# A change to a kernel

A Trainium2 kernel in raw Bass. Each change is traced through the code before it is run; then its result is given, and at the end why.

## The inputs

From the reference program:

~~~python
D_MODEL = 1024
BATCH = 1
SEQ = 256
DEPTH = 1
DEC_BATCH = 1
DEC_SEQ = 256
PAST_LEN = 128
PLE_DIM = 256
EPS = 1e-6
CONV_K = 4
SSD_HEADS = 16
SSD_HEAD_DIM = 64
SSD_INNER = SSD_HEADS * SSD_HEAD_DIM
SSD_GROUPS = 4
SSD_STATE = 128
SSD_XBC = SSD_INNER + 2 * SSD_GROUPS * SSD_STATE
SSD_CHUNK = 128
GDN_HEADS = 8
GDN_HEAD_DIM = 128
GDN_INNER = GDN_HEADS * GDN_HEAD_DIM
GDN_CHUNK = 64
PEER_HEADS = 8
PEER_KEYS = 128
PEER_EXPERTS = PEER_KEYS * PEER_KEYS
PEER_QDIM = 256
PEER_TOPK = 16
PEER_BLOCK = 128
IN_SIZES = (SSD_INNER, SSD_XBC, 2 * SSD_HEADS, 3 * GDN_INNER, GDN_INNER, 2 * GDN_HEADS, 2 * GDN_HEADS, D_MODEL, D_MODEL)
IN_COLS = sum(IN_SIZES)
IN_SPLITS = tuple(int(s) for s in np.cumsum(IN_SIZES)[:-1])
kernel_name = 'hybrid_bissd_bigdn_peer_encoder'
~~~

The reference program's inputs, by name, type and shape:

~~~text
x_prompt: float32 [1, 256, 1024]
x_sample: float32 [1, 256, 1024]
p_prompt: float32 [1, 1, 256, 256]
p_sample: float32 [1, 1, 256, 256]
norm_mix: float32 [1, 1024]
w_in: float32 [1, 1024, 9280]
ssd_conv_w: float32 [1, 4, 2048]
ssd_conv_b: float32 [1, 2048]
ssd_a_log: float32 [1, 2, 16]
ssd_dt_bias: float32 [1, 2, 16]
ssd_d: float32 [1, 16]
ssd_norm: float32 [1, 1024]
w_ssd_out: float32 [1, 1024, 1024]
gdn_conv_w: float32 [1, 4, 3072]
gdn_a_log: float32 [1, 2, 8]
gdn_dt_bias: float32 [1, 2, 8]
gdn_norm: float32 [1, 128]
w_gdn_out: float32 [1, 1024, 1024]
w_out: float32 [1, 1024, 1024]
norm_ffn: float32 [1, 1024]
peer_query: float32 [1, 1024, 2048]
peer_keys: float32 [1, 8, 2, 128, 128]
expert_u: float32 [1, 16384, 1024]
expert_v: float32 [1, 16384, 1024]
norm_ple: float32 [1, 1024]
w_ple_gate: float32 [1, 1024, 1024]
w_ple_proj: float32 [1, 256, 1024]
norm_final: float32 [1024]
~~~

## The kernel

This version passes the check below. Parts that the changes do not touch are left out, as marked.

~~~python
import collections
import numpy as np
import concourse.bass as bass
from concourse import mybir
from concourse.alu_op_type import AluOpType as ALU
ACT = mybir.ActivationFunctionType
AX = mybir.AxisListType
F32 = mybir.dt.float32
F32R = mybir.dt.float32r
U32 = mybir.dt.uint32
P = 128
SEQS = 2
L = 256
T = SEQS * L
TT = T // P
# ... lines 16 to 29 left out
DENSE = 3
TD = DENSE * P
PICK = T // P - DENSE
# ... lines 33 to 74 left out
    def take(self, name, shape, dt=F32):
        size = 4 * int(np.prod(shape[1:]))
        size += -size % 32
        assert self.at + size <= self.end, (name, self.at + size - self.end)
        t = self.nc.alloc_sbuf_tensor_at(f"{name}_sb", shape, dt, offset=self.at)
        self.at += size
        return t
def bits32(x):
    return x.bitcast(F32)
# ... lines 84 to 86 left out
AT_XT, AT_OG, AT_CH, AT_WORK, AT_END = 57.25, 73.25, 89.25, 169.25, 222.5
# ... lines 88 to 93 left out
def build(nc, ins, outs):
# ... lines 95 to 100 left out
    def region(start, end):
        return Region(nc, base + int(start * KB), base + int(end * KB))
    m.sem, m.region = sem, region
    m.held = {e.engine: nc.alloc_semaphore(name=n) for e, n in ((nc.scalar, "act_passed_a_wait"), (nc.gpsimd, "pool_passed_a_wait"), (nc.vector, "dve_passed_a_wait"))}
    r = region(0, AT_XT)
# ... lines 106 to 113 left out
    m.nh = r.take("n_high", [P, KT, T], F32R)
    m.nl = r.take("n_low", [P, KT, T], F32R)
# ... lines 116 to 118 left out
    m.ps = nc.alloc_psum_tensor("ps", [P, 8, CW], F32)
    m.gate_pre = nc.dram_tensor("gate_pre", (SIDE, P, T), F32, kind="Internal").ap()
# ... lines 121 to 142 left out
class NormT:
    def __init__(self, nc, m, region, tag, col):
        self.nc, self.m, self.col = nc, m, col
        self.xs = region.take(f"{tag}_scaled", [P, TT, D])
# ... lines 147 to 149 left out
    def act(self, act, ready=lambda tt: None, between=lambda: None):
        m = self.m
        for tt in range(TT):
            ready(tt)
            act.activation(self.xs[:, tt, :], m.h[:, tt, :], ACT.Square,
# ... lines 155 to 158 left out
        for kt in range(KT):
            act.wait_ge(self.turned, kt + 1)
            act.activation(m.nh[:, kt, :], m.ps[:, kt, :], ACT.Copy,
                           scale=m.colp[:, self.col + kt:self.col + kt + 1]).then_inc(self.high_done, 1)
    def dve(self, dve):
# ... lines 164 to 171 left out
        for kt in range(KT):
            dve.wait_ge(self.high_done, kt + 1)
            dve.scalar_tensor_tensor(m.nl[:, kt, :], m.ps[:, kt, :], m.colp[:, self.col + kt:self.col + kt + 1],
                                     bits32(m.nh[:, kt, :]), ALU.mult, ALU.subtract).then_inc(self.out_done, 1)
    def pe(self, pe):
        m = self.m
        for tt in range(TT):
            pe.wait_ge(self.scaled, tt + 1)
            for kt in range(KT):
                last = pe.transpose(m.ps[:, kt, tt * P:(tt + 1) * P], self.xs[:, tt, kt * P:(kt + 1) * P], sq(m, "eye"))
                if tt == TT - 1:
                    last.then_inc(self.turned, 1)
class NormTiles(NormT):
    def act(self, act, ready=lambda tt: None, between=lambda: None):
        m = self.m
        def squares(tt):
            ready(tt)
            act.activation(self.xs[:, tt, :], m.h[:, tt, :], ACT.Square,
                           accum_out=m.stat[:, 0, tt:tt + 1]).then_inc(self.sq_done, 1)
        def root(tt):
            act.wait_ge(self.ms_done, tt + 1)
            act.activation(m.stat[:, 2, tt:tt + 1], m.stat[:, 1, tt:tt + 1], ACT.Sqrt).then_inc(self.root_done, 1)
        squares(0)
        for tt in range(1, TT):
            squares(tt)
            root(tt - 1)
        root(TT - 1)
        between()
        for kt in range(KT):
            act.wait_ge(self.turned, kt + 1)
            act.activation(m.nh[:, kt, :], m.ps[:, kt, :], ACT.Copy,
                           scale=m.colp[:, self.col + kt:self.col + kt + 1]).then_inc(self.high_done, 1)
    def dve(self, dve, ready=lambda: None):
        m, st = self.m, Steps(dve, self.vec)
        def mean(tt):
            dve.wait_ge(self.sq_done, tt + 1)
            dve.tensor_scalar(m.stat[:, 1, tt:tt + 1], m.stat[:, 0, tt:tt + 1], 1.0 / D, EPS, ALU.mult, ALU.add).then_inc(self.ms_done, 1)
        def scale(tt):
            dve.wait_ge(self.root_done, tt + 1)
            st.done(dve.reciprocal(m.stat[:, 0, tt:tt + 1], m.stat[:, 2, tt:tt + 1]))
            dve.tensor_scalar(self.xs[:, tt, :], m.h[:, tt, :], m.stat[:, 0, tt:tt + 1], None,
                              ALU.mult).then_inc(self.scaled, 1)
        mean(0)
        for tt in range(1, TT):
            mean(tt)
            scale(tt - 1)
        scale(TT - 1)
        ready()
        for kt in range(KT):
            dve.wait_ge(self.high_done, kt + 1)
            dve.scalar_tensor_tensor(m.nl[:, kt, :], m.ps[:, kt, :], m.colp[:, self.col + kt:self.col + kt + 1],
                                     bits32(m.nh[:, kt, :]), ALU.mult, ALU.subtract).then_inc(self.out_done, 1)
def mixer_stages(nc, m):
    m.xt = m.region(AT_XT, AT_OG).take("ssd_tokens", [P, TT, D])
    at = lambda tile, name, dt: m.region(AT_CH + 2 * tile, AT_CH + 2 * tile + 8).take(f"first_{name}", [P, KT // 2, CW], dt)
    m.first_w, m.first_low, m.first_high = at(CH_K, "weights", F32), at(CH_K, "low", F32R), at(CH_Q, "high", F32R)
    m.og = m.region(AT_OG, AT_CH).take("gdn_tokens", [P, TT, D])
    m.ch = m.region(AT_CH, AT_WORK).take("channels", [P, N_CONV, T])
    r = m.region(AT_END - 4.25, AT_END)
    m.small = r.take("small", [P, TT, 64])
    m.decay = r.take("decay", [P, TT, 48])
    m.edk = r.take("gdn_decays", [P, 4, TT, 16])
    m.ned = r.take("gdn_neg_decay", [P, 2, TT, 16])
    for stage in (project_stage, ssd_stage, gdn_stage):
        stage(nc, m)
        end_stage(nc, m)
def log1p_coeffs():
    return [1.0 / (2 * n + 1) for n in range(0, 10)]
CH_X, CH_K, CH_V, CH_Q, CH_B, CH_C = 0, 8, 16, 24, 32, 36
def project_stage(nc, m):
    m.vt = m.ch[:, CH_X:CH_X + 8, :].rearrange("p (t a) n -> p t (a n)", t=TT)
    m.kt = m.ch[:, CH_V:CH_V + 8, :].rearrange("p (t a) n -> p t (a n)", t=TT)
    norm = NormTiles(nc, m, m.region(AT_CH, AT_WORK), "mix_norm", COL_MIX)
    x_in = [m.sem(f"tokens{tt}_loaded") for tt in range(TT)]
# ... lines 246 to 252 stand in the diff
    FIRST = (CH_K, CH_Q)
    NORMS_AT = [c + NH + LAG for c in FIRST]
    SPREAD_AT = [t + 3 for t in NORMS_AT]
    DECAYS_AT = NORMS_AT[0] + 1
    small_r, w_r, split_r = m.region(AT_XT, AT_OG), m.region(AT_OG, AT_CH), m.region(AT_WORK, AT_END - 4.25)
    w = w_r.take("w_slots", [P, 2, KT, CC])
    tmp = small_r.take("small_tmp", [P, 5, TT, 48])
    ws = small_r.take("w_small", [P, KT, 64])
# ... lines 261 to 268 stand in the diff
    norms_h, norms_l = (split_r.take(f"norms_{x}", [P, T], F32R) for x in ("high", "low"))
    strip = split_r.take("column_strip", [P, NH - 1 + P + 25], F32R)
    rows = split_r.take("row_selectors", [P, NH, P], F32R)
    w_in = [m.sem(f"w_slot{j}_loaded") for j in range(2)]
    part_in = [m.sem(f"w_first{h}_loaded") for h in range(2)]
    part_high, part_low = m.sem("w_first_high_done"), m.sem("w_first_low_done")
    ws_in, small_high, small_low = m.sem("w_small_loaded"), m.sem("w_small_high"), m.sem("w_small_low")
    high, low = m.sem("w_high_done"), m.sem("w_low_done")
    prod, taps0, conv, active = m.sem("channels_product"), m.sem("centre_tap"), m.sem("other_taps"), m.sem("channels_active")
    dve_s, gate_steps, act_small, dve_small = (m.sem(x) for x in ("conv_dve_steps", "small_dve_steps", "small_act", "small_dve"))
    exped, gate_out = m.sem("small_exps"), m.sem("gdn_decay_products")
    small_prod, small_out = m.sem("small_product"), m.sem("small_copied")
    small_staged, small_turned = m.sem("small_staged"), m.sem("small_turned")
    squared, summed, rooted, inverted, spread, scaled = (
        m.sem(x) for x in ("qk_squared", "qk_summed", "qk_rooted", "qk_inverted", "qk_spread", "qk_scaled"))
    split_h, split_l = m.sem("norms_high_done"), m.sem("norms_low_done")
    squared_h, squared_l = m.sem("qk_squares_high"), m.sem("qk_squares_low")
    made, zeroed = m.sem("selectors_made"), m.sem("strip_zeroed")
    turned, copied = m.sem("turned"), [m.sem(f"turned_copied_{x}") for x in ("act", "dve")]
    par = m.colp[:, COL_CONV:COL_MIX].rearrange("p (c k) -> p c k", k=5)
    HALF = KT // 2
    def laid(t):
        return t if t < CH_K else t + 16 if t < CH_V else t + 16 if t < CH_Q else t - 8 if t < CH_B else t - 24
    def tap(t, k):
        return par[:, laid(t), k:k + 1]
    def weights_of(c):
        return m.ins["w_conv"][laid(2 * c) // 2].rearrange("p (k n) -> p k n", n=CC)
    def turns_behind(t):
        for n, first in enumerate((CH_X + 6, CH_V + 6, CH_V + 14)):
            if first <= t < first + 8:
                return [8 * n + t - first]
        return []
    def turn(g):
        n, r = divmod(g, 8)
        half, tt = divmod(r, TT)
        return (CH_X, CH_V, CH_K)[n], (m.xt, m.vt, m.kt)[n], half, tt
    def head_of(t):
        for n, c in enumerate(FIRST):
            if c <= t < c + NH:
                return n * NH + t - c
        return None
    def spreads_behind(t):
        if SPREAD_AT[0] <= t < SPREAD_AT[0] + NH:
            return [t - SPREAD_AT[0]]
        k = 2 * (t - SPREAD_AT[1])
        return [NH + n for n in (k, k + 1) if 0 <= n < NH] if t < N_CONV else [NH + n for n in range(max(k, 0), NH)]
    def spread_bank(n):
        return 5 if n < NH else 4 + n % 2
    with nc.Block() as block:
        @block.sync
        def _(sp):
            def tokens(tt):
                x = m.ins["x_prompt"] if tt < TS else m.ins["x_sample"]
                sp.dma_start(m.h[:, tt, :], x[0, (tt % TS) * P:(tt % TS + 1) * P, :]).then_inc(x_in[tt], 16)
            def load(c):
                sp.dma_start(w[:, c % 2, :, :], weights_of(c)).then_inc(w_in[c % 2], 16)
            sq_src = m.ins["squares"].rearrange("p (n c) -> p n c", c=P)
            tokens(0)
            tokens(1)
            sp.dma_start(m.sq[:, 0, :], sq_src[:, 0, :]).then_inc(eye_in, 16)
            sp.dma_start(m.colp[:, :], m.ins["column_params"]).then_inc(col_in, 16)
            tokens(2)
            tokens(3)
            for h in range(2):
                ks = slice(h * HALF, (h + 1) * HALF)
                sp.dma_start(w[:, 0, ks, :], weights_of(0)[:, ks, :]).then_inc(part_in[h], 16)
            sp.dma_start(ws[:, :, :], m.ins["w_small"].rearrange("p (k n) -> p k n", n=64)).then_inc(ws_in, 16)
            load(1)
            sp.dma_start(m.rowp[:, :], m.ins["row_params"].broadcast_to([P, ROWS])).then_inc(const_in, 16)
            sp.dma_start(m.sq[:, 1:len(SQUARES), :], sq_src[:, 1:len(SQUARES), :]).then_inc(const_in, 16)
            sp.wait_ge(part_low, 2)
            load(2)
            for c in range(3, CHUNKS):
                sp.wait_ge(low, c - 2)
                load(c)
        @block.gpsimd
        def _(pool):
            pool.memset(m.eps[:, :], EPS)
            pool.memset(bits32(strip[:, :]), 0.0).then_inc(zeroed, 1)
            pool.wait_ge(zeroed, 1)
            pool.memset(bits32(strip[:, NH - 1:NH]), 1.0).then_inc(made, 1)
            for h in range(2):
                ks = slice(h * HALF, (h + 1) * HALF)
                pool.wait_ge(part_high, h + 1)
                pool.tensor_tensor(wl[:, 0, ks, :], w[:, 0, ks, :], bits32(wh[:, 0, ks, :]), ALU.subtract).then_inc(part_low, 1)
            pool.wait_ge(small_high, 1)
            pool.tensor_tensor(wsl[:, :, :], ws[:, :, :], bits32(wsh[:, :, :]), ALU.subtract).then_inc(small_low, 1)
            for c in range(1, CHUNKS):
                pool.wait_ge(high, c)
                pool.tensor_tensor(wl[:, c % 2, :, :], w[:, c % 2, :, :], bits32(wh[:, c % 2, :, :]), ALU.subtract).then_inc(low, 1)
# ... lines 359 to 362 left out
        def _(pe):
            def tile_product(t, ready=lambda k: None):
# ... lines 365 to 368 left out
                if t >= BANKS:
                    pe.wait_ge(conv, t - BANKS + 1)
                products(pe, m.ps[:, t % BANKS, :], [(wh[:, j, k, f], wl[:, j, k, f]) for k in range(KT)],
# ... lines 372 to 374 left out
                if k % HALF == 0:
                    pe.wait_ge(part_low, k // HALF + 1)
            def spreads(t):
                for n in spreads_behind(t):
                    if n == 0:
                        pe.wait_ge(made, 2)
                        pe.wait_ge(act_small, 1)
                    if n % NH == 0:
                        pe.wait_ge(split_l, n // NH + 1)
                    if n >= 1:
                        pe.wait_ge(scaled, n if n <= NH else n - 1)
                    for last, part in enumerate((norms_h, norms_l)):
                        ins = pe.matmul(m.ps[:, spread_bank(n), :], rows[:, n % NH, :], part[:, :], start=last == 0, stop=last == 1)
                    ins.then_inc(spread, 1)
            pe.wait_ge(eye_in, 16)
            norm.pe(pe)
            for t in range(N_CONV):
                tile_product(t, first if t == 0 else lambda k: None)
                if t == 1:
                    pe.wait_ge(small_low, 1)
                    products(pe, m.ps[0:64, 6, :], [(wsh[:, k, :], wsl[:, k, :]) for k in range(KT)],
                             [(m.nh[:, k, :], m.nl[:, k, :]) for k in range(KT)]).then_inc(small_prod, 1)
                if t == 2:
                    pe.wait_ge(small_staged, 1)
                    for tt in range(TT):
                        last = pe.transpose(m.ps[:, 7, tt * 64:(tt + 1) * 64], small_t[:, tt * P:(tt + 1) * P], sq(m, "eye")[0:64, 0:64])
                    last.then_inc(small_turned, 1)
                k = head_of(t - LAG)
                if k is not None:
                    if k == 0:
                        pe.wait_ge(made, 1)
                    if k == NH:
                        pe.wait_ge(rooted, 1)
                    pe.wait_ge(squared_l, k + 1)
                    j = k % NH
                    column = strip[:, NH - 1 - j:NH - 1 - j + P]
                    pe.matmul(m.ps[:, 4, :], column, s2_high[:, k % SQUARED, :], start=j == 0, stop=False)
                    pe.matmul(m.ps[:, 4, :], column, s2_low[:, k % SQUARED, :], start=False, stop=j == NH - 1).then_inc(summed, 1)
                if t == DECAYS_AT:
                    pe.wait_ge(const_in, 32)
                    pe.wait_ge(dve_small, 1)
                    g = m.decay[:, :, 32:48]
                    for n, mask in enumerate(("le", "ge", "gt", "lt")):
                        last = pe.matmul(m.ps[:, 5, n * 64:(n + 1) * 64], sq(m, mask), g, start=True, stop=True)
                    last.then_inc(gate_out, 1)
                spreads(t)
                for g in turns_behind(t):
                    base, _, half, tt = turn(g)
                    if base == CH_K:
                        pe.wait_ge(scaled, 4 * half + 4)
                    else:
                        pe.wait_ge(active, base + 4 * half + 4)
                    if g >= 2:
                        pe.wait_ge(copied[g % 2], g // 2)
                    for a in range(4):
                        last = pe.transpose(m.ps[:, 6 + g % 2, a * P:(a + 1) * P],
                                            m.ch[:, base + half * 4 + a, tt * P:(tt + 1) * P], sq(m, "eye"))
                    last.then_inc(turned, 1)
            spreads(N_CONV)
        @block.scalar
        def _(act):
            def split(c):
                act.wait_ge(w_in[c % 2], 16 * (c // 2 + c % 2))
                act.activation(wh[:, c % 2, :, :], w[:, c % 2, :, :], ACT.Copy).then_inc(high, 1)
            def first_weights():
                for h in range(2):
                    ks = slice(h * HALF, (h + 1) * HALF)
                    act.wait_ge(part_in[h], 16)
                    act.activation(wh[:, 0, ks, :], w[:, 0, ks, :], ACT.Copy).then_inc(part_high, 1)
                act.wait_ge(col_in, 16)
            def silu(t):
                ct = m.ch[:, t, :]
                act.wait_ge(conv, t + 1)
                act.activation(ct, ct, ACT.Silu).then_inc(active, 1)
# ... lines 449 to 459 stand in the diff
                        _, out, half, tt = turn(g)
                        act.wait_ge(turned, g + 1)
                        act.activation(out[:, tt, half * CW:(half + 1) * CW], m.ps[:, 6, :], ACT.Copy).then_inc(copied[0], 1)
            norm.act(act, lambda tt: act.wait_ge(x_in[tt], 16), first_weights)
            split(1)
            act.wait_ge(ws_in, 16)
            act.activation(wsh[:, :, :], ws[:, :, :], ACT.Copy).then_inc(small_high, 1)
            for t in range(N_CONV):
                if t:
                    copies(t - 1)
                if t == 2:
                    act.wait_ge(small_prod, 1)
                    act.activation(small_t[:, :], m.ps[0:64, 6, :], ACT.Copy).then_inc(small_staged, 1)
                if t == 3:
                    act.wait_ge(small_turned, 1)
                    act.activation(m.small[:, :, :], m.ps[:, 7, 0:TT * 64].rearrange("p (t n) -> p t n", n=64),
                                   ACT.Copy).then_inc(small_out, 1)
                act.wait_ge(prod, t + 1)
                act.activation(m.ch[:, t, :], m.ps[:, t % BANKS, :], ACT.Identity, bias=tap(t, 4), scale=tap(t, 2)).then_inc(taps0, 1)
                if t % 2 == 1 and t // 2 + 2 < CHUNKS:
                    split(t // 2 + 2)
                if t:
                    silu(t - 1)
                if t == 3:
                    act.wait_ge(const_in, 32)
                    act.activation(tab[:, :], m.rowp[:, ROW_ALOG:ROW_ALOG + 48], ACT.Exp).then_inc(exped, 1)
                    act.wait_ge(gate_steps, 3)
                    act.activation(tmp[:, 2, :, :], tmp[:, 1, :, :], ACT.Exp).then_inc(exped, 1)
                    act.wait_ge(small_out, 1)
                    act.activation(m.small[:, :, 48:64], m.small[:, :, 48:64], ACT.Sigmoid)
                for n in range(2):
                    if t == NORMS_AT[n]:
                        act.wait_ge(summed, (n + 1) * NH)
                        act.activation(norms[:, :], m.ps[:, 4, :], ACT.Sqrt, bias=m.eps[:, 0:1]).then_inc(rooted, 1)
                    if t == NORMS_AT[n] + 1:
                        act.wait_ge(inverted, n + 1)
                        act.activation(norms_h[:, :], norms[:, :], ACT.Copy).then_inc(split_h, 1)
                if t == DECAYS_AT + 1:
                    act.wait_ge(gate_out, 1)
                    act.activation(m.edk[:, :, :, :], m.ps[:, 5, 0:256].rearrange("p (a t n) -> p a t n", a=4, n=16),
                                   ACT.Exp).then_inc(act_small, 1)
            silu(N_CONV - 1)
            copies(N_CONV - 1)
        @block.vector
        def _(dve):
            st, sm = Steps(dve, dve_s), Steps(dve, gate_steps)
            bias = m.rowp[:, ROW_BIAS:ROW_BIAS + 48].unsqueeze(1).broadcast_to([P, TT, 48])
            z, nz, e, s, q = (tmp[:, n, :, :] for n in range(5))
            def gates_first():
                dve.wait_ge(small_out, 1)
                dve.wait_ge(const_in, 32)
                sm.done(dve.tensor_tensor(z, m.small[:, :, 0:48], bias, ALU.add))
                sm.done(dve.tensor_scalar(nz, z, -1.0, None, ALU.mult))
                sm.done(dve.tensor_tensor(nz, nz, z, ALU.min))
            def gates_second():
                dve.wait_ge(exped, 2)
                sm.done(dve.tensor_scalar(nz, e, 2.0, None, ALU.add))
                sm.done(dve.reciprocal(nz, nz))
                sm.done(dve.tensor_tensor(s, e, nz, ALU.mult))
                sm.done(dve.tensor_tensor(e, s, s, ALU.mult))
                co = log1p_coeffs()
                sm.done(dve.tensor_scalar(q, e, co[-1], None, ALU.mult))
                for c in co[-2:0:-1]:
                    sm.done(dve.scalar_tensor_tensor(q, q, c, e, ALU.add, ALU.mult))
                sm.done(dve.scalar_tensor_tensor(q, q, co[0], s, ALU.add, ALU.mult))
                sm.done(dve.tensor_scalar(z, z, 0.0, None, ALU.max))
                sm.done(dve.scalar_tensor_tensor(m.small[:, :, 0:48], q, 2.0, z, ALU.mult, ALU.add))
                sm.done(dve.tensor_scalar(tab[:, :], tab[:, :], -1.0, None, ALU.mult))
                dve.tensor_tensor(m.decay[:, :, :], m.small[:, :, 0:48], tab[:, :].unsqueeze(1).broadcast_to([P, TT, 48]),
                                  ALU.mult).then_inc(dve_small, 1)
            def copies(t):
                for g in turns_behind(t):
                    if g % 2 == 1:
                        _, out, half, tt = turn(g)
                        dve.wait_ge(turned, g + 1)
                        dve.tensor_copy(out[:, tt, half * CW:(half + 1) * CW], m.ps[:, 7, :]).then_inc(copied[1], 1)
            def scale(n):
                dve.wait_ge(spread, n + 1)
                c = m.ch[:, FIRST[n // NH] + n % NH, :]
                dve.scalar_tensor_tensor(c, c, 1.0 if n < NH else GDN_D ** -0.5, m.ps[:, spread_bank(n), :],
                                         ALU.mult, ALU.mult).then_inc(scaled, 1)
            norm.dve(dve, lambda: dve.wait_ge(col_in, 16))
            for t in range(N_CONV):
                if t == 3:
                    gates_first()
                if t == 4:
                    gates_second()
                for n in range(2):
                    if t == NORMS_AT[n] + 1:
                        dve.wait_ge(rooted, n + 1)
                        dve.reciprocal(norms[:, :], norms[:, :]).then_inc(inverted, 1)
                    if t == NORMS_AT[n] + 2:
                        dve.wait_ge(split_h, n + 1)
                        dve.tensor_tensor(norms_l[:, :], norms[:, :], bits32(norms_h[:, :]), ALU.subtract).then_inc(split_l, 1)
                if t == DECAYS_AT + 2:
                    dve.wait_ge(act_small, 1)
                    dve.tensor_scalar(m.ned[:, :, :, :], m.edk[:, 0:2, :, :], -1.0, None, ALU.mult)
                if t:
                    copies(t - 1)
                    for n in spreads_behind(t - 1):
                        scale(n)
                y = m.ch[:, t, :].rearrange("p (s l) -> p s l", l=L)
                x = m.ps[:, t % BANKS, :].rearrange("p (s l) -> p s l", l=L)
                k = head_of(t - LAG)
# ... lines 564 to 570 stand in the diff
                    xx = x[:, :, 0:L - lo] if lo else x[:, :, hi:L]
                    op = dve.scalar_tensor_tensor(yy, xx, tap(t, k), yy, ALU.mult, ALU.add)
                    if n < 2:
                        st.done(op)
                    else:
                        op.then_inc(conv, 1)
            copies(N_CONV - 1)
            for t in (N_CONV - 1, N_CONV):
                for n in spreads_behind(t):
                    scale(n)
class SideGates:
    PER = 2
    TRIPS = 4
    def __init__(self, m, tag, first, second=None):
        self.m, self.first, self.two = m, first, second is not None
        r = m.h_region()
        self.w = r.take(f"{tag}_gate_w", [P, KT, P])
        slots = [[x.take(f"{tag}_gate_{part}{n}", [P, KT, P], F32R) for part in ("high", "low")] for n, x in enumerate((r, second)) if x]
        self.wh, self.wl = ([slots[b % len(slots)][part] for b in range(self.PER)] for part in range(2))
        self.out = r.take(f"{tag}_gate_out", [P, T])
        self.loaded, self.high_done, self.low_done, self.filled, self.copied, self.stored = (
            m.sem(f"{tag}_gate_{x}") for x in ("loaded", "high_done", "low_done", "product", "copied", "stored"))
    def sp(self, sp, beside=lambda q: None):
        n = self.PER * self.TRIPS
        sp.sem_inc(self.stored, 16)
        def load(q):
            chunk, f = divmod(self.first + q, 4)
            a, half = divmod(chunk, 2)
            src = self.m.ins["w_gates"][4 * a + 2 + half].rearrange("p (k n) -> p k n", n=CW)[:, :, f * P:(f + 1) * P]
            sp.dma_start(self.w[:, :, :], src).then_inc(self.loaded, 16)
        load(0)
        for q in range(n):
            if q + 1 < n:
                sp.wait_ge(self.low_done, q + 1)
                load(q + 1)
            sp.wait_ge(self.copied, q + 2)
            sp.dma_start(self.m.gate_pre[self.first + q], self.out[:, :]).then_inc(self.stored, 16)
            beside(q)
        sp.wait_ge(self.stored, 16 * (n + 1))
    def high(self, act, i, b):
        hold(act, self.m, self.loaded, i * (16 * self.PER) + 16 * (b + 1))
        if not self.two:
            hold(act, self.m, self.filled, i * self.PER + (b + 1))
        elif i or b:
            act.wait_ge(self.filled, i * self.PER + b)
        act.activation(self.wh[b][:, :, :], self.w[:, :, :], ACT.Copy).then_inc(self.high_done, 1)
    def low(self, dve, i, b):
        dve.wait_ge(self.high_done, i * self.PER + (b + 1))
        dve.tensor_tensor(self.wl[b][:, :, :], self.w[:, :, :], bits32(self.wh[b][:, :, :]), ALU.subtract).then_inc(self.low_done, 1)
    def copy(self, act, i, b):
        hold(act, self.m, self.filled, i * self.PER + (b + 2))
        hold(act, self.m, self.stored, i * (16 * self.PER) + 16 * (b + 1))
        act.activation(self.out[:, :], self.m.ps[:, 7, :], ACT.Copy).then_inc(self.copied, 1)
    def pe(self, pe, i, b, first, last):
        m = self.m
        if first == 0:
            pe.wait_ge(self.low_done, i * self.PER + (b + 1))
            pe.wait_ge(self.copied, i * self.PER + (b + 1))
        for n in range(first, last):
            k, part = divmod(n, 3)
            ins = pe.matmul(m.ps[:, 7, :], (self.wl if part == 2 else self.wh)[b][:, k, :], (m.nl if part == 1 else m.nh)[:, k, :],
                            start=n == 0, stop=n == 3 * KT - 1)
        if last == 3 * KT:
            ins.then_inc(self.filled, 1)
def ssd_stage(nc, m):
    regions = [m.region(AT_OG, AT_CH), m.region(AT_WORK, AT_END - 4.25)]
    e = [regions[1].take(f"mix{s}", [P, 2, 3, SSD_R, P]) for s in range(SEQS)]
    per = lambda name, shape: [regions[s].take(f"{name}{s}", shape) for s in range(SEQS)]
    sems = lambda name: [m.sem(f"ssd_{name}{s}") for s in range(SEQS)]
    steps_h, steps_l = ([regions[s].take(f"decay_steps_{x}{s}", [P, TS, SSD_R, P], F32R) for s in range(SEQS)] for x in ("high", "low"))
    dec_h, dec_l = (regions[0].take(f"decay_{x}", [P, TT, 2 * SSD_H], F32R) for x in ("high", "low"))
    masks = regions[1].take("ssd_masks", [P, 3, P], F32R)
    mask_of = {name: masks[:, n, :] for n, name in enumerate(("gt", "lt", "ones"))}
    split_high, split_low = m.sem("decay_high"), m.sem("decay_low")
    sc, xd = per("masked_scores", [P, 2, 3, P]), per("x_dt", [P, 2, TS, SSD_R, SSD_P])
# ... lines 646 to 652 left out
    with nc.Block() as block:
# ... lines 654 to 657 left out
        def _(act):
            act.activation(dec_h[:, :, :], m.decay[:, :, 0:2 * SSD_H], ACT.Copy).then_inc(split_high, 1)
            for name, mask in mask_of.items():
                last = act.activation(mask, sq(m, name), ACT.Copy)
            last.then_inc(split_high, 1)
            act.sem_inc(side.copied, 1)
            def low_steps(g, d, s):
                act.wait_ge(summed[s], g * 2 + d + 1)
                mask = sq(m, "ge" if d else "le")
                for t in range(TS):
                    for h in range(SSD_R):
                        col = g * SSD_R + d * SSD_H + h
                        last = act.activation(steps_l[s][:, t, h, :], mask, ACT.Copy, scale=bits32(dec_l[:, TS * s + t, col:col + 1]))
# ... lines 671 to 690 left out
        def _(pool):
            pool.wait_ge(split_high, 1)
            for g in range(SSD_G):
                for d in range(2):
                    mask = sq(m, "ge" if d else "le").unsqueeze(1).broadcast_to([P, SSD_R, P])
                    for s in range(SEQS):
                        pool.wait_ge(summed[s], g * 2 + (d + 1))
                        for t in range(TS):
                            col = bits32(dec_h[:, TS * s + t, g * SSD_R + d * SSD_H:(g + 1) * SSD_R + d * SSD_H]).unsqueeze(2)
# ... lines 700 to 744 left out
        def _(dve):
            st = Steps(dve, dve_s)
            dve.wait_ge(split_high, 1)
            dve.tensor_tensor(dec_l[:, :, :], m.decay[:, :, 0:2 * SSD_H], bits32(dec_h[:, :, :]), ALU.subtract).then_inc(split_low, 1)
# ... lines 749 to 786 left out
def gdn_stage(nc, m):
# ... lines 788 to 792 left out
    spare = m.region(AT_CH + 2 * CH_B, AT_CH + 2 * N_CONV)
    work = m.region(AT_WORK, AT_END - 4.25)
# ... lines 795 to 830 left out
    with nc.Block() as block:
# ... lines 832 to 851 left out
        def _(act):
            act.sem_inc(side.copied, 1)
            with act.Fori(0, TRIPS) as i:
                for u in U:
                    hh, s = lanes[u]
                    hold(act, m, ks_done[u], i + 1)
                    for n, base in enumerate((CH_K, CH_Q)):
                        last = act.activation(kq[u][:, n:n + 1, :], m.ch[:, bass.ds(i * HEADS + (hh + base), 1), s * L:(s + 1) * L],
                                              ACT.Copy)
# ... lines 861 to 865 left out
                for u in U:
                    act.wait_ge(kq_done[u], i + 1)
                    kk = whole(u).rearrange("p (c a n) -> p c a n", c=2, a=2)
                    act.activation(both(vn[u]), kk[:, :, 1, :], ACT.Copy).then_inc(qk_copied[u], 1)
                    hold(act, m, out_done[u], i + 1)
                    act.activation(invs[u][:, :, :], pair(sq(m, "eye")), ACT.Copy).then_inc(eye_laid[u], 1)
                for u in U:
                    hh, s = lanes[u]
                    for n, it in enumerate(first):
                        t = TS * s + it % 2
                        scale = m.edk[:, 2 + n, t, bass.ds(i * HEADS + (hh + n * GDN_H), 1)]
                        last = act.activation(kd[u][:, n, :], m.kt[:, t, bass.ds(i * (HEADS * P) + hh * P, P)], ACT.Copy, scale=scale)
                    last.then_inc(kd_done[u], 1)
                for lv in range(NL):
                    for u in U:
                        act.wait_ge(y_done[u], i * NL + (lv + 1))
                        act.activation(y[u], whole4(u)[:, 2:4, :], ACT.Copy).then_inc(y_copied[u], 1)
# ... lines 883 to 885 left out
                def new_values(u, n, it):
                    beta = m.small[:, TS * lanes[u][1] + it % 2, bass.ds(i * HEADS + (48 + lanes[u][0] + it // 2 * GDN_H), 1)]
                    return act.activation(vn[u][:, it, :], part4(u)[:, n, :], ACT.Copy, scale=beta)
# ... lines 889 to 894 left out
                for u in U:
                    act.wait_ge(s_done[u], i + 1)
                    act.activation(st8[u], both(whole4(u)), ACT.Copy).then_inc(s_copied[u], 1)
# ... lines 898 to 903 left out
            for k in range(KT // 2):
                act.wait_ge(piece_in[k], 16)
                act.activation(m.first_high[:, k, :], m.first_w[:, k, :], ACT.Copy).then_inc(piece_high, 1)
# ... lines 907 to 930 left out
        def _(dve):
# ... lines 932 to 938 left out
            with dve.Fori(0, TRIPS) as i:
# ... lines 940 to 942 left out
                for u in U:
# ... lines 944 to 950 left out
                    st.done(dve.scalar_tensor_tensor(both(at[u]), both(at[u]), -1.0, at[u][:, 2:4, :], ALU.mult, ALU.subtract))
# ... lines 952 to 992 left out
            for k in range(KT // 2):
                dve.wait_ge(piece_high, k + 1)
                dve.tensor_tensor(m.first_low[:, k, :], m.first_w[:, k, :], bits32(m.first_high[:, k, :]), ALU.subtract)
# ... lines 996 to 1084 left out
class Stream:
# ... lines 1086 to 1102 left out
    def high(self, act, n):
# ... lines 1104 to 1109 left out
        act.activation(self.wh[:, j, :, :], self.w[:, j, :, :], ACT.Copy).then_inc(self.high_done, 1)
    def low(self, eng, n):
        j = n % 2
        eng.wait_ge(self.high_done, n + 1 - self.ready)
        eng.tensor_tensor(self.wl[:, j, :, :], self.w[:, j, :, :], bits32(self.wh[:, j, :, :]),
                          ALU.subtract).then_inc(self.low_done, 1)
# ... lines 1116 to 1151 left out
def merge_programs(m):
# ... lines 1153 to 1159 left out
    over = m.region(AT_XT, AT_CH)
    mh, ml = over.take("merged_high", [P, KT, T], F32R), over.take("merged_low", [P, KT, T], F32R)
    r = m.region(AT_CH, AT_END)
    yh, yl = r.take("mixer_high", [P, KT, T], F32R), r.take("mixer_low", [P, KT, T], F32R)
    mT = r.take("merged", [P, KT, T])
# ... lines 1165 to 1171 left out
    (silu, gated, squared, reduced, meaned, rooted, dve_s, scaled, turned, t_high, t_out, sig, mixed, m_high, m_low, added) = (
        m.sem(f"merge_{x}") for x in ("silu", "z_multiplied", "squared", "reduced", "meaned", "rooted", "dve_steps", "scaled",
# ... lines 1174 to 1222 left out
    def scalar(act):
        def squares(a, first):
            for tt in range(TT):
# ... lines 1226 to 1228 left out
                act.activation(sqs[:, tt % 2, :], y[a][:, tt, :], ACT.Square).then_inc(squared, 1)
# ... lines 1230 to 1250 left out
        for a in range(2):
            for kt in range(KT):
                act.wait_ge(turned, KT * a + kt + 1)
                col = COL_GDNN if a else COL_SSDN + kt
                act.activation(yh[:, kt, :], m.ps[:, kt, :], ACT.Copy, scale=m.colp[:, col:col + 1]).then_inc(t_high, 1)
            for n in range(2):
                stream.act(act, FIRST[a] + n, lambda: sigmoids(2 * a + n))
                if a:
                    for f in range(4):
                        act.wait_ge(mixed, 8 + 4 * n + f + 1)
                        act.activation(mh[:, 4 * n + f, :], mT[:, 4 * n + f, :], ACT.Copy).then_inc(m_high, 1)
        stream.act(act, OUT, lambda: None)
    def vector(dve):
        st = Steps(dve, dve_s)
        def reduce(a, first):
            for tt in range(TT):
                dve.wait_ge(squared, first + tt + 1)
# ... lines 1268 to 1294 left out
        for a in range(2):
            for kt in range(KT):
                dve.wait_ge(t_high, KT * a + kt + 1)
                col = COL_GDNN if a else COL_SSDN + kt
                dve.scalar_tensor_tensor(yl[:, kt, :], m.ps[:, kt, :], m.colp[:, col:col + 1], bits32(yh[:, kt, :]),
                                         ALU.mult, ALU.subtract).then_inc(t_out, 1)
            if a == 0:
                scale(1)
            for n in range(2):
# ... lines 1304 to 1312 left out
                if a:
                    for f in range(4):
                        dve.wait_ge(m_high, 4 * n + f + 1)
                        dve.tensor_tensor(ml[:, 4 * n + f, :], mT[:, 4 * n + f, :], bits32(mh[:, 4 * n + f, :]),
                                          ALU.subtract).then_inc(m_low, 1)
# ... lines 1318 to 1321 left out
def expert_stages(nc, m):
    g_dense = m.g_dense
    a_dense = nc.dram_tensor("a_dense", (PEER_K, P, T), F32, kind="Internal").ap()
    m.scores = m.region(AT_SCORES, AT_SCORES + 32).take("key_scores", [P, TT, NHZ, PEER_K])
    sel = m.region(AT_SCORES, AT_SCORES + KB_SELECTED)
# ... lines 1327 to 1331 left out
class FfnNorm(NormT):
    def act(self, act, merge):
        m = self.m
        for tt in range(TT):
            act.wait_ge(merge.added, TT + tt + 1)
            act.activation(self.xs[:, tt, :], m.h[:, tt, :], ACT.Square,
# ... lines 1338 to 1340 left out
        for kt in range(KT):
            act.wait_ge(self.turned, kt + 1)
            act.activation(m.nh[:, kt, :], m.ps[:, kt, :], ACT.Copy,
                           scale=m.colp[:, self.col + kt:self.col + kt + 1]).then_inc(self.high_done, 1)
    def dve(self, dve, merge):
# ... lines 1346 to 1365 left out
        for kt in range(KT):
            dve.wait_ge(self.high_done, kt + 1)
            dve.scalar_tensor_tensor(m.nl[:, kt, :], m.ps[:, kt, :], m.colp[:, self.col + kt:self.col + kt + 1],
                                     bits32(m.nh[:, kt, :]), ALU.mult, ALU.subtract).then_inc(self.out_done, 1)
# ... lines 1370 to 1385 left out
class Query:
    def __init__(self, nc, m, merge):
        self.m, self.merge = m, merge
        weights, r = m.region(AT_SCORES + 32, AT_SCORES + 32 + 3 * 16), m.region(AT_END - KB_DOWN, AT_END)
        self.stream = Stream(m, weights, weights, "query", [m.ins["peer_query"][n] for n in range(4)])
        self.norm = FfnNorm(nc, m, m.region(AT_SCORES + 32 + 3 * 16, AT_END), "ffn_norm", COL_FFN)
        self.qT = r.take("queries", [P, NHZ, T])
# ... lines 1393 to 1433 left out
    def act(self, act, split):
# ... lines 1435 to 1438 left out
        def copies(p):
            for f in range(4):
                g = 4 * p + f
                act.wait_ge(self.stream.prod, g + 1)
                act.activation(self.qT[:, g, :], self.m.ps[:, g % 8, :], ACT.Copy).then_inc(self.q_out, 1)
# ... lines 1444 to 1447 left out
        for g in range(4, 4 * TT):
            act.wait_ge(self.scored, g + 1)
            act.activation(self.scores_of(g), self.m.ps[:, g % 8, :], ACT.Copy).then_inc(self.out_act, 1)
# ... lines 1451 to 1458 left out
def up_stage(nc, m, g_dense, a_dense, down, opening, merge):
# ... lines 1460 to 1475 left out
    r = m.region(AT_SCORES + 32, AT_END - KB_DOWN)
    take = lambda name, shape, dt=F32: r.take(f"up_{name}", shape, dt)
    u, uh, ul = take("u", [P, RING, KT, P]), take("u_high", [P, RING, KT, P], F32R), take("u_low", [P, RING, KT, P], F32R)
    av = take("gelu", [P, RING, T])
# ... lines 1480 to 1497 left out
    def vector(dve):
# ... lines 1499 to 1501 left out
        def low_part():
            j, n = split[0], split[0] % RING
            dve.wait_ge(high, j + 1)
            dve.tensor_tensor(ul[:, n, :, :], u[:, n, :, :], bits32(uh[:, n, :, :]), ALU.subtract).then_inc(low, 1)
# ... lines 1506 to 1529 left out
        for c, (tt, h0, h1) in enumerate(ORDER):
# ... lines 1531 to 1551 left out
            dve.tensor_tensor(gate, best[:, h0:h1, :], top1, ALU.subtract).then_inc(maxed, 1)
# ... lines 1553 to 1572 left out
            st.done(dve.scalar_tensor_tensor(at_f[:, ks], at_f[:, ks], float(TD if tt < DENSE else T),
# ... lines 1574 to 1660 left out
    def scalar(act):
        act.sem_inc(gelu, RING)
        def split(j):
            n = j % RING
            act.wait_ge(u_in[n], 16 * (j // RING + 1))
            act.activation(uh[:, n, :, :], u[:, n, :, :], ACT.Copy).then_inc(high, 1)
# ... lines 1667 to 1697 left out
class FirstBlock:
# ... lines 1699 to 1705 left out
    def value_high(self, act, j):
        act.activation(self.vh[:, j, :], self.v[:, j, :], ACT.Copy).then_inc(self.v_high, 1)
    def weight_high(self, act, j):
        act.wait_ge(self.weighed, j + 1)
        act.activation(self.wh[:, j, :], self.a[:, j, :], ACT.Copy).then_inc(self.w_high, 1)
    def value_low(self, dve, j):
        dve.wait_ge(self.v_high, j + 1)
        dve.tensor_tensor(self.vl[:, j, :], self.v[:, j, :], bits32(self.vh[:, j, :]), ALU.subtract).then_inc(self.v_low, 1)
# ... lines 1714 to 1718 left out
    def weight_lows(self, dve):
        for j in range(DOWN_J):
            dve.wait_ge(self.w_high, j + 1)
            dve.tensor_tensor(self.wl[:, j, :], self.a[:, j, :], bits32(self.wh[:, j, :]), ALU.subtract).then_inc(self.w_low, 1)
class DownLoads:
    def __init__(self, nc, m, g_dense, a_dense):
        r = m.region(AT_END - KB_DOWN, AT_END)
# ... lines 1726 to 1737 left out
def down_stage(nc, m, down, g_dense, a_dense):
# ... lines 1739 to 1741 left out
    BANKS = 2 * DENSE
    r = m.region(AT_SCORES + KB_SELECTED, AT_END - KB_DOWN)
    take = lambda name, shape, dt=F32: r.take(f"down_{name}", shape, dt)
# ... lines 1745 to 1750 left out
    r = m.region(AT_SCORES + 80, AT_END - KB_DOWN)
    wp = take("w_ple_proj", [P, 2, KP, CW])
    wh[0], wl[0] = (take(f"w0_{x}", [P, JB, TD], F32R) for x in ("high", "low"))
    pT, odd = take("p_t", [P, KP, T]), take("odd_rows_sum", [P, PICK, D])
# ... lines 1755 to 1757 left out
    o = m.region(AT_END - KB_DOWN + 32, AT_END)
# ... lines 1759 to 1767 left out
    (bank_done, whole, sq_done, ms_done, root_done, scaled, turned, n_high, n_low, high, low, gates, gate, p_done, added, squared,
     meaned, rooted, y_done, stored, p_in, gain_in, dve_s) = (
        ple(x) for x in ("bank_done", "tile_whole", "squares_done", "mean_done", "root_done", "scaled_done", "turned", "high_done",
                         "low_done", "w_high_done", "w_low_done", "gate_products", "gate", "projected", "added", "squared",
# ... lines 1772 to 1787 left out
    with nc.Block() as block:
        @block.sync
        def _(sp):
# ... lines 1791 to 1804 left out
            sp.dma_start(pT[:, :, :], m.ins["p_t"].rearrange("p (k t) -> p k t", t=T)).then_inc(p_in, 16)
# ... lines 1806 to 1849 left out
        def _(dve):
# ... lines 1851 to 1857 left out
            def split(i, b):
                n = i * 2 + b
                for j in range(JB):
                    dve.wait_ge(v_high, n * JB + (j + 1))
                    dve.tensor_tensor(vl[b][:, j, :], v[:, b, j, :], bits32(vh[b][:, j, :]), ALU.subtract).then_inc(v_low, 1)
                    dve.wait_ge(w_high, n * JB + (j + 1))
                    dve.tensor_tensor(wl[b][:, j, :], a[:, b, j, :], bits32(wh[b][:, j, :]), ALU.subtract).then_inc(w_low, 1)
# ... lines 1865 to 1909 left out
            def weights_low(n):
                for k in range(PIECES):
                    dve.wait_ge(high, n * PIECES + k + 1)
                    ks = slice(k * PIECE, (k + 1) * PIECE)
                    dve.tensor_tensor(pwl[n][:, ks, :], pw[n][:, ks, :], bits32(pwh[n][:, ks, :]), ALU.subtract).then_inc(low, 1)
            def normed_low(x):
                t = slice(TILE_ORDER[x] * P, (TILE_ORDER[x] + 1) * P)
                for b in range(2):
                    dve.wait_ge(n_high, 2 * x + b + 1)
                    dve.tensor_tensor(m.nl[:, 4 * b:4 * b + 4, t], turn_bank(x, b), bits32(m.nh[:, 4 * b:4 * b + 4, t]),
                                      ALU.subtract).then_inc(n_low, 1)
# ... lines 1921 to 1927 left out
            def final_mean(x):
                dve.wait_ge(squared, TT + x + 1)
# ... lines 1930 to 1968 left out
            dve.wait_ge(squared, LAST_GATE + 1)
# ... lines 1970 to 1981 left out
        def _(act):
# ... lines 1983 to 1985 left out
            for j in range(JB):
                act.activation(vh[1][:, j, :], v[:, 1, j, :], ACT.Copy).then_inc(v_high, 1)
                act.wait_ge(weighed, JB + j + 1)
                act.activation(wh[1][:, j, :], a[:, 1, j, :], ACT.Copy).then_inc(w_high, 1)
            with act.Fori(1, NB // 2) as i:
                for b in range(2):
                    act.wait_ge(v_in[b], i * 16 + 16)
                    act.wait_ge(prod, i * 2 + (b + 1))
                    for j in range(JB):
                        act.activation(vh[b][:, j, :], v[:, b, j, :], ACT.Copy).then_inc(v_high, 1)
                        act.wait_ge(weighed, i * (2 * JB) + (b * JB + j + 1))
                        act.activation(wh[b][:, j, :], a[:, b, j, :], ACT.Copy).then_inc(w_high, 1)
            def weights_high(n):
                act.wait_ge(w_in[n], 16)
                for k in range(0, KT, PIECE):
                    act.activation(pwh[n][:, k:k + PIECE, :], pw[n][:, k:k + PIECE, :], ACT.Copy).then_inc(high, 1)
            def stats(x):
                act.wait_ge(whole, x + 1)
                act.activation(xs[:, x % 2, :], m.h[:, TILE_ORDER[x], :], ACT.Square, accum_out=m.stat[:, 0, x:x + 1]).then_inc(sq_done, 1)
                act.wait_ge(ms_done, x + 1)
                act.activation(m.stat[:, 2, x:x + 1], m.stat[:, 1, x:x + 1], ACT.Sqrt).then_inc(root_done, 1)
            def normed_high(x):
                act.wait_ge(turned, x + 1)
                t = slice(TILE_ORDER[x] * P, (TILE_ORDER[x] + 1) * P)
                for b in range(2):
                    act.activation(m.nh[:, 4 * b:4 * b + 4, t], turn_bank(x, b), ACT.Copy).then_inc(n_high, 1)
# ... lines 2012 to 2016 left out
            def squares(g, c=slice(0, CW)):
                n, x = divmod(g, TT)
                act.wait_ge(added, g + 1)
                act.activation(pw[0][:, g, c], m.h[:, TILE_ORDER[x], n * CW + c.start:n * CW + c.stop], ACT.Square,
                               accum_out=fin[:, n, x:x + 1]).then_inc(squared, 1)
# ... lines 2022 to 2031 left out
            act.wait_ge(bank_done, BANKS)
# ... lines 2033 to 2055 left out
        def _(pe):
# ... lines 2057 to 2067 left out
            def block_products(i, b, stop=False):
# ... lines 2069 to 2071 left out
                for q in range(BANKS):
# ... lines 2073 to 2075 left out
            for j in range(JB):
                pe.wait_ge(v_low, j + 1)
                pe.wait_ge(w_low, j + 1)
                for q in range(BANKS):
# ... lines 2080 to 2115 left out
            for q in range(BANKS):
# ... lines 2117 to 2136 left out
def layouts(**a):
# ... lines 2138 to 2140 left out
    cols = lambda v: v.reshape(-1, P).T
# ... lines 2142 to 2157 left out
    d = {
        "x_prompt": f["x_prompt"], "x_sample": f["x_sample"],
        "p_t": np.concatenate([f["p_prompt"][0, 0], f["p_sample"][0, 0]], axis=0).T.reshape(PLE // P, P, T).transpose(1, 0, 2)
# ... lines 2161 to 2185 left out
~~~

## The check

Each version is built for the chip and then run in the instruction-level simulator with its race detector on. The run must end, and the outputs must be finite and agree with the reference within bounds. A version can fail by a data race, a semaphore race, a deadlock, NaN or inf, wrong values, a read of memory that it has not written, or a refusal by the build. The simulator fills memory that was never written with NaN and refuses most reads of bytes that still belong to an earlier tile.

## Change 1, to the kernel above

~~~diff
--- before.py
+++ after.py
@@ -246,7 +246,8 @@
     eye_in, col_in, const_in = m.sem("eye_loaded"), m.sem("columns_loaded"), m.sem("constants_loaded")
     CC = 2 * P
     CHUNKS = N_CONV // 2
-    BANKS = 4
+    BANKS = 3
+    SQUARE_BANK = 3
     NH = GDN_H
     SQUARED = 2
     LAG = 2
@@ -261,8 +262,7 @@
     wsh, wsl = small_r.take("w_small_high", [P, KT, 64], F32R), small_r.take("w_small_low", [P, KT, 64], F32R)
     tab = small_r.take("a_coefficients", [P, 48])
     small_t = small_r.take("small_t", [64, T])
-    s2_low = m.region(AT_WORK, AT_WORK + 4).take("squares_low", [P, SQUARED, T], F32R)
-    s2 = split_r.take("squares_of", [P, SQUARED, T])
+    s2_low = split_r.take("squares_low", [P, SQUARED, T], F32R)
     s2_high = m.h_region().take("squares_high", [P, SQUARED, T], F32R)
     wh, wl = split_r.take("w_high", [P, 2, KT, CC], F32R), split_r.take("w_low", [P, 2, KT, CC], F32R)
     norms = split_r.take("norms_of", [P, T])
@@ -449,11 +449,13 @@
                 k = head_of(t)
                 if k is not None:
                     act.wait_ge(active, t + 1)
+                    if k:
+                        act.wait_ge(squared_l, k)
+                    act.activation(m.ps[:, SQUARE_BANK, :], ct, ACT.Square).then_inc(squared, 1)
+                    act.wait_ge(squared, k + 1)
                     if k >= SQUARED:
                         act.wait_ge(summed, k - SQUARED + 1)
-                    act.activation(s2[:, k % SQUARED, :], ct, ACT.Square).then_inc(squared, 1)
-                    act.wait_ge(squared, k + 1)
-                    act.activation(s2_high[:, k % SQUARED, :], s2[:, k % SQUARED, :], ACT.Copy).then_inc(squared_h, 1)
+                    act.activation(s2_high[:, k % SQUARED, :], m.ps[:, SQUARE_BANK, :], ACT.Copy).then_inc(squared_h, 1)
             def copies(t):
                 for g in turns_behind(t):
                     if g % 2 == 0:
@@ -564,7 +566,7 @@
                 if k is not None:
                     dve.wait_ge(squared_h, k + 1)
                     j = k % SQUARED
-                    dve.tensor_tensor(s2_low[:, j, :], s2[:, j, :], bits32(s2_high[:, j, :]), ALU.subtract).then_inc(squared_l, 1)
+                    dve.tensor_tensor(s2_low[:, j, :], m.ps[:, SQUARE_BANK, :], bits32(s2_high[:, j, :]), ALU.subtract).then_inc(squared_l, 1)
                 dve.wait_ge(taps0, t + 1)
                 for n, (k, lo, hi) in enumerate(((0, 2, 0), (1, 1, 0), (3, 0, 1))):
                     yy = y[:, :, lo:L - hi]
~~~

### Trace

1. The hunks, in order.
   - Constants: `BANKS` goes from 4 to 3 and `SQUARE_BANK = 3` is new. This touches PSUM banks 0-3 and every `t % BANKS` and `t - BANKS + 1`.
   - Allocation: `s2` (SBUF) is removed, and `s2_low` moves from `m.region(AT_WORK, AT_WORK + 4)` to the `split_r.take` where `s2` stood, with shape `[P, SQUARED, T]`.
   - ACT `silu`: the Square now writes `m.ps[:, SQUARE_BANK, :]`. A wait `squared_l >= k` is added for k > 0. The `summed` wait moves between Square and Copy, and the Copy reads bank 3.
   - DVE: the subtract reads bank 3 instead of `s2`.

2. Space. `split_r` begins at `AT_WORK`, and `s2` stood before `wh, wl` as the first printed take from it. It held 2 × 512 × 4 = 4096 bytes per partition. The new `s2_low` has the same count and 4-byte dtype, so every later take keeps its offset. The old `s2_low` lay on those same bytes, so the old subtract worked in place. Growth is zero, and no printed line still names `s2`.

3. Are the new operands legal? ACT writes fp32 into PSUM and reads it back, and the tile is 512 fp32, one 2 KiB bank. The DVE subtract has one PSUM input (bank 3) and one SBUF input (`s2_high`), with an SBUF output. The Trainium skill's PSUM page allows a VectorE instruction one tensor input from PSUM, and only one is given. GpSimd is not involved. `m.ch[:, t, :]` is `[P, T]` with T = 512; `CW`'s definition is left out, but the kernel already pairs `m.ch[:, t, :]` with `m.ps[:, t % BANKS, :]`. All shapes match.

4. Does any PE write still reach bank 3 inside the loop? `tile_product` uses `t % 3`, so banks 0, 1, 2. Sums go to bank 4, decays to 5, spreads to 5 and then 4/5, the small product to 6, small transposes to 7, turns to 6/7. ACT's Identity and DVE's `x` both use `t % BANKS`, so they follow PE. Bank 3 belongs to ACT and DVE alone once the norm has finished.

5. The norm transposes all eight banks first. Could the first Square in bank 3 meet the norm's read by DVE of `m.ps[:, 3, :]`? The first Square is for tile 8, in `silu(8)` at ACT trip 9. It follows `act.wait_ge(conv, 9)`. The conv operations sit after all of `norm.dve` in the DVE program, and VectorE is strict FIFO. DVE's norm read of bank 3 is therefore eight tiles behind. The PE transposes of bank 3 precede it through `turned`. Lines 365-374, where a wait on the norm output may stand, are partly left out, but the conv chain does not need them.

6. Product bank reuse with three banks. Tile 0 is in bank 0, 1 in 1, 2 in 2. Tile 3 returns to bank 0 and waits `conv >= 1`; tile 10 (bank 1) waits `conv >= 8`, meaning tiles 0-7, with tile 7 its previous user; tile 39, if `N_CONV` is 40 as the group ranges imply, waits `conv >= 37`, its predecessor being 36. `conv` rises only on the third tap, after DVE waited `taps0`, so ACT's Identity read and DVE's reads are both over. The intermediate taps carry `st.done`. No read of the old tile is left open.

7. Bank 3 by hand, k = 0 (tile 8). No `squared_l` wait is needed, as there is no earlier square. Square raises `squared` to 1, ACT waits 1, Copy reads bank 3 and raises `squared_h` to 1. DVE waits `squared_h >= 1`, subtracts, and raises `squared_l` to 1.
   k = 1: ACT waits `squared_l >= 1`, so DVE's read of square 0 is over before the overwrite. ACT's own Copy of square 0 is also complete, since `squared_l` = 1 followed `squared_h` = 1.
   k = 8 (tile 24): it waits `squared_l >= 8`, all heads of the first group. k = 15 waits 15. The counts are exact, and ACT and DVE never touch the bank together.

8. Slots of `s2_high` and `s2_low`. For k = 2, the Copy into slot 0 waits `summed >= 1`, after both PE matmuls of head 0, because the increment is on the second matmul, and the tensor engine page says matmuls complete in program order. DVE's write of `s2_low` slot 0 follows `squared_h >= 3`, which followed that wait. Moving `summed` below Square is harmless, since Square no longer writes SBUF. Reads of `s2_low` come only after `squared_l`, so nothing unwritten is read.

9. Can the new wait close a cycle? ACT trip t+1 runs `silu(t)` and waits `squared_l >= k`, which DVE gives for head k-1 (within a group: tile t-1, at DVE trip t+1). In that trip the subtract stands before `dve.wait_ge(taps0, t + 2)`, and ACT trip t+1 has already issued that Identity anyway. The subtract needs `squared_h >= k`, raised in ACT trip t. DVE trip t needs `taps0 >= t + 1`, raised in ACT trip t before `silu(t-1)`. So the dependency runs backwards only.

10. DVE trip t+1 has earlier waits: `copies(t)` on `turned` and `scale(n)` on `spread`, both from PE trip t. For t = 24..31 (second group, with spreads 21-28 and turns 22-29 alongside), PE trip t waits `squared_l` for tile t-2 (DVE trip t), `scaled` up to n (DVE trip t), `active` 20 or 24 (ACT trips 20, 24), and `copied` of g-2, from ACT and DVE trip t-1. None needs ACT past its trip t. At t = 24 the spread is n = 3, waiting `scaled >= 3`, given by `scale(2)` in DVE trip 24. At t = 30 the turn g = 16 waits `scaled >= 4`, long met. This does not deadlock.

11. Does the tighter product wait deadlock? PE trip t waits for DVE trip t-3. DVE trip 3 needs `small_out` from ACT trip 3, which needs PE trip 2; PE trip 2 has no `conv` wait because 2 < 3. DVE trip 4 needs `exped >= 2` from ACT trip 3, whose `gate_steps` wait is fed by DVE trip 3. PE trip 6 is the first to wait for DVE trip 3. Norm trips: ACT 18 waits `summed >= 8`, from PE trip 17, which needs `squared_l >= 8` from DVE 17, fed by ACT 16. All point to earlier trips.

12. Semaphores and values. `squared_l` gains a second waiter but keeps its one incrementer, so no wait has an ambiguous increment. The square in PSUM is the same fp32 value; high plus low stays the same split. Later stages start behind `end_stage`, whose body is left out.

13. Weighing. No fault was found. The riskiest access is ACT's Square overwriting bank 3 while DVE may still read the prior square; `act.wait_ge(squared_l, k)` closes it. Next is the product bank reuse at `t % 3`, closed by `pe.wait_ge(conv, t - BANKS + 1)`. The forecast is that the version will pass.

Verdict before the run: it passes the check (chance of passing: 93 in 100).

### Result

The version passed the check. It also gave the right result on a Trainium2 chip.

## Why change 1 passed

A near version failed with a data race:

~~~text
RaceCondition: Single-core race (core 0)
WRITE(squares_low_sb_77) without proper synchronization with prior op READ(w_high_sb_79) which is Pool instruction #18, but this WRITE is only synchronized with Pool instructions through #15.
Prior Instruction I-162 :  PL TensorTensor wait:S[w_high_done]>=6 out=[dt.float32r@w_low_sb_80_set:[[4096, 128], [1, 2048]]] in=[dt.float32@w_slots_sb_70_set:[[4096, 128], [1, 2048]], dt.float32@w_high_sb_79_set:[[4096, 128], [1, 2048]]] op=AluOpType.subtract  update:S[w_low_done]++1
[cut]
~~~

From that version to this one:

~~~diff
--- before.py
+++ after.py
@@ -263,5 +263,5 @@
     tab = small_r.take("a_coefficients", [P, 48])
     small_t = small_r.take("small_t", [64, T])
-    s2_low = m.region(AT_WORK, AT_WORK + 4).take("squares_low", [P, SQUARED, T], F32R)
+    s2_low = split_r.take("squares_low", [P, SQUARED, T], F32R)
     s2_high = m.h_region().take("squares_high", [P, SQUARED, T], F32R)
     wh, wl = split_r.take("w_high", [P, 2, KT, CC], F32R), split_r.take("w_low", [P, 2, KT, CC], F32R)
~~~

The easiest place to break was space. The change deletes `s2`, the first printed `split_r.take`, which held 2 × 512 × 4 = 4096 bytes at `AT_WORK`. The old `s2_low` lay on exactly those bytes through `m.region(AT_WORK, AT_WORK + 4)`. If only `s2` goes, `wh` becomes the first take, and its slot 0 (8 × 256 × 4 = 8192 bytes) starts under `s2_low`. The line `s2_low = split_r.take("squares_low", [P, SQUARED, T], F32R)` gives `s2_low` the old room, so `wh` stays clear of it.

The near version kept the fixed region, and its message names that pair: a write of `squares_low_sb_77` against a Pool read of `w_high_sb_79`. The read waits `w_high_done>=6`, so it is chunk 6, slot 0. The writer's instruction is cut; it is likely the DVE subtract for the first head. No semaphore orders that write behind the Pool read, and the rule comes from the message.

The PSUM side is closed by code. `act.wait_ge(squared_l, k)` keeps the next Square off bank 3 until DVE has read the last one. `BANKS = 3` keeps the products in banks 0 to 2. A VectorE instruction may take one PSUM tensor input, per the Trainium skill's PSUM page, and the subtract takes just one.

The trace in hindsight. The forecast was right. Step 2 decided the space by finding that the new `s2_low` takes the bytes `s2` left, and step 7 decided bank 3.

Step 10 is false in one place: "For t = 24..31 ... PE trip t waits `squared_l` for tile t-2". Trips 24 and 25 have no such wait, since `head_of(22)` and `head_of(23)` give None; the second group's waits fall on trips 26 to 33. Step 11's close, "All point to earlier trips", is also too broad: DVE trip 3 waits on ACT trip 3, whose `gate_steps` wait is fed by DVE trip 3, and PE trip 17 waits on DVE trip 17. These same-trip waits close no cycle because of the order inside each trip, as ACT raises `small_out` before it waits on `gate_steps`.

Step 12 leaves `end_stage`, whose body is left out, and step 5 sets aside left-out lines of the tile product. The pass settles for this program that no deadlock or bank 3 conflict was reported, and the separate chip run gave right values.

To carry over. When a buffer is removed from a sequentially filled region, check every tile placed by fixed address over its bytes: the next take slides under it, and waits written for the old layout may not order the new pair.
